# A change to a kernel

A Trainium2 kernel in raw Bass. Each change is traced through the code before it is run; then its result is given, and at the end why.

## The inputs

From the reference program:

~~~python
D_MODEL = 1024
BATCH = 1
SEQ = 256
DEPTH = 1
DEC_BATCH = 1
DEC_SEQ = 256
PAST_LEN = 128
N_MOD = 6
D_SGU = D_MODEL
CHUNK = 128
SGU_HEADS = D_SGU // 128
SGU_HEAD_DIM = D_SGU // SGU_HEADS
D_POOL = D_MODEL
POOL_WINDOWS = (2, 4, 8, 16)
POOL_GROUPS = len(POOL_WINDOWS)
POOL_GROUP_DIM = D_POOL // POOL_GROUPS
N_BRANCH = 2
D_IN = 2 * D_SGU + D_POOL + N_BRANCH * D_MODEL
N_GROUPS = 4
EXPERTS_PER_GROUP = 8
N_EXPERTS = N_GROUPS * EXPERTS_PER_GROUP
TOP_K = 2
D_EXPERT = D_MODEL // 2
EXPERT_BLOCK = 128
ALPHA = (2.0 * DEPTH) ** 0.25
BETA = (8.0 * DEPTH) ** -0.25
LN_EPS = 1e-5
kernel_name = "hybrid_sgu_pool_hmoe_encoder"
_drawn_inputs = setup_inputs
def setup_inputs(seed: int = 0) -> dict:
    key = jax.random.key(seed)
    ks = jax.random.split(key, 32)
    def nrm(k, shape, scale):
        return jax.random.normal(k, shape, jnp.float32) * scale
    L, D = DEPTH, D_MODEL
    return {
        "x_prompt": nrm(ks[0], (BATCH, SEQ, D), 1.0),
        "x_sample": nrm(ks[1], (DEC_BATCH, DEC_SEQ, D), 1.0),
        "c_prompt": nrm(ks[2], (BATCH, D), 1.0),
        "c_sample": nrm(ks[3], (DEC_BATCH, D), 1.0),
        "w_mod": nrm(ks[4], (L, D, N_MOD * D), 0.5 * D ** -0.5),
        "b_mod": nrm(ks[5], (L, N_MOD * D), 0.01),
        "w_in": nrm(ks[6], (L, D, D_IN), D ** -0.5),
        "b_in": nrm(ks[7], (L, D_IN), 0.01),
        "w_spatial": nrm(ks[8], (L, SGU_HEADS, CHUNK, CHUNK), CHUNK ** -0.5),
        "b_spatial": 1.0 + nrm(ks[9], (L, SGU_HEADS, CHUNK), 0.1),
        "sgu_g": 1.0 + nrm(ks[10], (L, D_SGU), 0.05),
        "sgu_b": nrm(ks[11], (L, D_SGU), 0.01),
        "w_pool": nrm(ks[12], (L, POOL_GROUPS, POOL_GROUP_DIM, POOL_GROUP_DIM), POOL_GROUP_DIM ** -0.5),
        "pool_scale": 1.0 + nrm(ks[13], (L, D_POOL), 0.05),
        "w_branch_a": nrm(ks[14], (L, D_SGU, D), D_SGU ** -0.5),
        "w_branch_b": nrm(ks[15], (L, D_POOL, D), D_POOL ** -0.5),
        "w_out": nrm(ks[16], (L, D, D), BETA * D ** -0.5),
        "ln1_g": 1.0 + nrm(ks[17], (L, D), 0.05),
        "ln1_b": nrm(ks[18], (L, D), 0.01),
        "w_router_group": nrm(ks[19], (L, D, N_GROUPS), D ** -0.5),
        "b_router_group": nrm(ks[20], (L, N_GROUPS), 0.01),
        "w_router_expert": nrm(ks[21], (L, D, N_EXPERTS), D ** -0.5),
        "b_router_expert": nrm(ks[22], (L, N_EXPERTS), 0.01),
        "w_exp_gate": nrm(ks[23], (L, N_EXPERTS, D, D_EXPERT), D ** -0.5),
        "w_exp_up": nrm(ks[24], (L, N_EXPERTS, D, D_EXPERT), D ** -0.5),
        "w_exp_down": nrm(ks[25], (L, N_EXPERTS, D_EXPERT, D), BETA * D_EXPERT ** -0.5),
        "ln2_g": 1.0 + nrm(ks[26], (L, D), 0.05),
        "ln2_b": nrm(ks[27], (L, D), 0.01),
    }
def setup_inputs(seed=0):
    import zlib
    import numpy as np
    out = dict(_drawn_inputs(seed))
    spreads = {}
    factors = {'b_mod': 8.0,
     'b_in': 8.0,
     'b_spatial': 8.0,
     'sgu_g': 22.994,
     'sgu_b': 64.0,
     'pool_scale': 8.0,
     'ln1_b': 5.219,
     'b_router_group': 57.491,
     'b_router_expert': 51.264,
     'ln2_b': 6.241}
    for name, (base, spread) in spreads.items():
        noise = np.random.default_rng([zlib.crc32(name.encode()), seed]).standard_normal(out[name].shape)
        drawn = base * np.exp(spread * noise) if base else spread * noise
        out[name] = __import__('jax').numpy.asarray(drawn.astype(out[name].dtype))
    for name, factor in factors.items():
        out[name] = (out[name] * factor).astype(out[name].dtype)
    return out
~~~

## The kernel

This version passes the check below. Parts that the changes do not touch are left out, as marked.

~~~python
import concourse.bass as bass
from concourse import mybir
from contextlib import ExitStack
from functools import partial
D = 1024
REQ = 2
SEQ = 256
TOK = REQ * SEQ
KC = D // 128
TILES = TOK // 128
HALF = 64
D_IN = 5 * D
NEXP = 32
# ... lines 14 to 17 left out
CAP = 64
ASSIGN = 2 * TOK
FURTHER = ASSIGN // CAP
LAST_ROW = (NEXP + FURTHER) * CAP
ROUNDS = NEXP + FURTHER + 8
WINDOWS = (2, 4, 8, 16)
ALPHA = 2.0 ** 0.25
EPS = 1e-5
# ... lines 26 to 32 left out
def hybrid_encoder(nc, x_prompt, x_sample, c_prompt, c_sample, w_mod, b_mod, w_in, b_in, w_spatial,
# ... lines 34 to 40 left out
    round_y = nc.dram_tensor("round_y", (ROUNDS * CAP, D), f32).ap()
    ctx = ExitStack()
    with ctx:
        base = (nc.sbuf_base + 63) // 64 * 64
        def at(name, shape, dt, off):
            return nc.alloc_sbuf_tensor_at(name, shape, dt, offset=base + off)
        def sem(name):
            return ctx.enter_context(nc.semaphore(name))
        K = 1024
        SLOT = 48 * K
        R0 = 3 * SLOT
        S0 = R0 + 16 * K
# ... lines 53 to 71 left out
        wo_hi = [[at(f"wo_hi{c}{j}", [128, 2, 512], f32r, o) for j, o in enumerate(places)] for c, places in enumerate((
            [S0 + 9728 + 25088, S0 + 9728 + 29184, 2 * SLOT + 32 * K, 2 * SLOT + 36 * K], [32 * K + 4096 * j for j in range(4)]))]
        wo_lo = [at(f"wo_lo{c}", [128, KC, 512], f32r, SLOT + 16 * K * c) for c in range(2)]
        z_row = [at(f"z_row{i}", [128, D], f32, SLOT + (32 + 4 * i) * K) for i in range(2)]
        squares1 = at("squares1", [128, D], f32, SLOT + 40 * K)
# ... lines 77 to 91 stand in the diff
        wp_raw = at("wp_raw", [128, 4, 2, 256], f32, R0)
        bs_bc = at("bs_bc", [128, 8, 128], f32, R0 + 8 * K)
        res = at("res", [128, TILES, D], f32, R0)
        cst = at("cst", [128, C_END], f32, S0)
# ... lines 96 to 104 left out
        route_w = at("route_w", [128, 2, TILES], f32, S0 + 2432)
# ... lines 106 to 108 left out
        slots = at("slots", [128, CAP], f32, S0 + 2816)
        next_slots = at("next_slots", [128, CAP], f32, S0 + 2048)
        T0 = S0 + 9728
        P0 = T0 + 38912
# ... lines 113 to 120 stand in the diff
        wp_lo = at("wp_lo", [128, 2, 256], f32r, T0 + 6144)
        PADW = SEQ + 16
        zrow = at("zrow", [128, 512], f32, T0 + 4096)
        zpad = [at(f"zpad{i}", [128, REQ, PADW], f32, T0 + 8192 + 2176 * i) for i in range(2)]
# ... lines 125 to 132 left out
        h2_lo = [at(f"h2_lo{i}", [128, KC, 128], f32r, T0 + o) for i, o in enumerate((12288, 16384, 20480, 8192))]
# ... lines 134 to 139 left out
        onehot = at("onehot", [128, 2, TILES, NEXP], f32, T0 + 2432)
        both = at("both", [128, TILES + 1, NEXP], bf16, Q0 + 1760)
# ... lines 142 to 144 left out
        q1 = at("q1", [128, 16, TILES], f32, Q0 + 3680)
# ... lines 146 to 150 left out
        assert Q0 + 3936 + base <= nc.sbuf_usable_end
        x_by_expert = at("x_by_expert", [128, 4, KC, CAP], f32, T0 + 24576)
        x_by_pair = at("x_by_pair", [128, 4, 4, 2, CAP], f32, T0 + 24576)
        x_rows = at("x_rows", [128, 512], f32, S0 + 5632)
# ... lines 155 to 160 stand in the diff
        sel_x = at("sel_x", [128, TILES, 2, CAP], f32r, T0)
        yout = [at(f"yout{i}", [128, 512], f32, o) for i, o in enumerate((T0 + 2048, S0 + 3584, S0 + 5632))]
# ... lines 163 to 175 stand in the diff
        s_x = [sem(f"s_x{r}") for r in range(REQ)]
        s_ws = sem("s_ws")
# ... lines 178 to 193 left out
        s_out = sem("s_out")
# ... lines 195 to 215 left out
        act_sq = sem("act_sq")
# ... lines 217 to 224 left out
        act_res = sem("act_res")
        dve_c = sem("dve_c")
# ... lines 227 to 253 left out
        dve_sel = sem("dve_sel")
        pe_sel = sem("pe_sel")
        act_sel = sem("act_sel")
# ... lines 257 to 259 left out
        e_gu = [sem(f"e_gu{s}") for s in range(3)]
        e_half = sem("e_half")
        e_dn = [sem(f"e_dn{d}") for d in range(2)]
        y_st = [sem(f"y_st{s}") for s in range(3)]
        x_st = sem("x_st")
# ... lines 265 to 280 stand in the diff
        f_m = sem("f_m")
        f_o = sem("f_o")
        pool_f = sem("pool_f")
        block = ctx.enter_context(nc.Block())
# ... lines 285 to 292 left out
        class Chain:
            def __init__(self, e, s):
                self.e, self.s, self.n = e, s, 0
            def did(self, ins):
                ins.then_inc(self.s, 1)
                self.n += 1
                return self.n
            def sync(self):
                self.e.wait_ge(self.s, self.n)
# ... lines 302 to 317 left out
        def columns_of(e, kc):
            if e // 4 % 2 == 0:
                return x_by_expert[:, e % 4, kc, :]
# ... lines 321 to 326 stand in the diff
                if u >= 2:
                    sp.wait_ge(dve_wlo, 4 * (u - 1))
                sp.dma_start(raw[:, u % 2, :, :], unit_source(u)).then_inc(s_w[u % 2], 16)
            def load_mod(m):
                sp.wait_ge(pe_mod, m - 1)
                sp.dma_start(modraw[:, m % 2, :, :], mod_source(m)).then_inc(s_m[m % 2], 16)
            for r, x in enumerate((x_prompt, x_sample)):
                sp.dma_start(xin[:, 2 * r:2 * r + 2, :], x[0, :, :].rearrange("(i p) d -> p i d", p=128)).then_inc(s_x[r], 16)
            for m in range(KC):
                if m == 6:
                    sp.dma_start(raw[:, 0, :, 0:256], unit_source(0)[:, :, 0:256]).then_inc(s_wfirst, 16)
# ... lines 338 to 380 left out
            for e in range(3, NEXP - 2):
                if e == 3:
                    done = sp.value_load(tab[0:1, 1, 1:2], min_val=0, max_val=16)
                    for first, freed, loaded in ((0, gum_half, e_half), (2, m_sem["gum"], e_gu[0])):
                        sp.wait_ge(freed, 1)
                        sp.sem_inc(sp_go, 1)
                        sp.wait_ge(x_sem["gum"], done + 1)
                        sp.sem_inc(sp_go, 1)
                        for tile, w in ((gate_w[0], w_exp_gate), (up_w[0], w_exp_up)):
                            for k in (first, first + 4):
                                sp.dma_start(tile[:, k:k + 2, :], gate_src(w, 3)[:, k:k + 2, :]).then_inc(loaded, 16)
# ... lines 392 to 394 left out
            next_down(29, 1)
# ... lines 396 to 409 stand in the diff
            for i in range(2):
# ... lines 411 to 493 left out
            def store(y, turn, done, rows):
                row = turn * CAP
                pool.dma_start(round_y[bass.ds(row, rows), 0:512], y[0:rows, :]).then_inc(done, 16)
                pool.dma_start(round_y[bass.ds(row, rows), 512:1024], y[64:64 + rows, :]).then_inc(done, 16)
            def turns_of(e):
                more = pool.value_load(tab[0:1, 0, bass.ds(e, 1)], min_val=0, max_val=7)
                first = pool.value_load(tab[0:1, 1, bass.ds(e, 1)], min_val=0, max_val=FURTHER)
                return more, first
            def further_rounds(e, more, first):
                def store_further(r):
                    turn = pool.snap(e + 1 + first + r)
                    pool.wait_ge(x_sem["yo"], first + r + 2)
                    pool.sem_inc(pool_go, 1)
                    store(yout_x, turn, x_st, CAP)
                with pool.If(more > 0):
                    with pool.Fori(0, more) as r:
                        store_further(r)
            round_halves = round_y[:, :].rearrange("t (h n) -> (t h) n", h=2)
            def expert(e, s):
                more, first = turns_of(e)
                if e >= 2:
                    further_rounds(e, more, first)
                pool.wait_ge(m_sem["yo"], e + 1)
                pool.indirect_dma_start(round_halves, bass.IndirectOffsetOnAxis(store_row[:, e:e + 1], 0), yout[s][:, :], None,
                                        bounds_check=2 * LAST_ROW - 1, oob_is_err=False).then_inc(y_st[s], 16)
                if e < 2:
# ... lines 520 to 538 stand in the diff
                pool.tensor_tensor(y_second[i][:, :], y_second[i][:, :], ln2_bc[:, 1, :], ALU.add).then_inc(pool_f, 1)
        @block.tensor
        def _(pe):
            def mm(out, lhsT, rhs, start=True, stop=True):
                return pe.matmul(out, lhsT, rhs, start=start, stop=stop, skip_group_check=True)
            pe.wait_ge(s_param, 80)
            pe.transpose(COL[:, 0:64], prow[0:64, :], ident[0:64, 0:64]).then_inc(pe_pro, 1)
# ... lines 546 to 559 left out
            for i in range(TILES):
# ... lines 561 to 563 left out
                for kc in range(KC):
                    bank = B[2 * (i % 2) + kc // 4]
# ... lines 566 to 800 left out
            def h_transposes(hd, bank, sm):
                pe.sem_inc(pe_go, 1)
                view = hd[CAP:128, :].rearrange("c (p f) -> c f p", f=FC)
                for fc in range(FC):
                    x = pe.transpose(bank[:, CAP * fc:CAP * fc + CAP], view[:, fc, :], ident[CAP:128, CAP:128])
                x.then_inc(sm["htr"], 1)
# ... lines 807 to 814 left out
                    selected_alone(1, B[2], slice(0, 4)).then_inc(m_sem["xs"], 1)
# ... lines 816 to 818 left out
                    selected(sel, B[2], 0).then_inc(m_sem["xs"], 1)
                    selected(sel, B[4], 1).then_inc(m_sem["xs"], 1)
# ... lines 821 to 829 left out
            def pair_begun(n):
                pe.wait_ge(m_sem["sl"], 4 + n // 4)
                pe.wait_ge(m_sem["xt"], 5 + n)
                chunk_selected(2 * (n % 4), range(TILES))
# ... lines 834 to 840 stand in the diff
                d = e % 2
                pe.wait_ge(m_sem["ht"], e + 1)
                pe.wait_ge(e_dn[d], 16 * (e // 2 + 1))
                if e == 0:
# ... lines 845 to 850 stand in the diff
                    x_transposes(x_rows, B[4]).then_inc(m_sem["xtr"], 1)
                down(hid_t, d, B[1], range(FC // 2, FC)).then_inc(m_sem["ym"], 1)
            def gate_up_landed(e):
# ... lines 854 to 856 left out
                pe.wait_ge(e_gu[s], 32 * (e // 3 + 1) + (32 if s == 0 and e >= 3 else 0))
            def main_gate_up(e):
                s = e % 3
                last = e == NEXP - 1
# ... lines 861 to 864 left out
                if e == 0:
                    pe.wait_ge(m_sem["xt"], 1)
                    gate_up(partial(columns_of, e), s, B[0], m_sem, halves=(m_sem["xt"], 2), order=(0, 1, 4, 5, 2, 3, 6, 7), half_done=gum_half)
# ... lines 868 to 878 stand in the diff
                main_transposes(e)
# ... lines 880 to 887 left out
            def rest(e):
                pairs = pairs_selected(e)
# ... lines 890 to 899 stand in the diff
                main_down(e)
# ... lines 901 to 903 left out
            def other_turns_ended(e):
                ahead = pe.value_load(tab[0:1, 1, e:e + 1], min_val=0, max_val=FURTHER)
                pe.wait_ge(x_sem["yo"], ahead + 1)
                pe.sem_inc(pe_go, 1)
            def expert(e):
                more = pe.value_load(tab[0:1, 0, bass.ds(e, 1)], min_val=0, max_val=7)
                parted(pe, f"pe_{e}", more)
                if e > 2:
                    rest(e - 1)
                main_gate_up(e)
                joined_again(pe, f"pe_{e}")
            def turns_of(e):
                more = pe.value_load(tab[0:1, 0, bass.ds(e, 1)], min_val=0, max_val=7)
                first = pe.value_load(tab[0:1, 1, bass.ds(e, 1)], min_val=0, max_val=16)
                return more, first
            def further_selected(turns, chosen, count):
                pe.wait_ge(dve_h2lo, TILES)
                pe.wait_ge(x_sem["yo"], turns + 1)
                pe.wait_ge(chosen, count)
                selected(sel_x, B[6], 0)
                selected(sel_x, B[7], 1).then_inc(x_sem["xs"], 1)
# ... lines 925 to 936 left out
                pe.wait_ge(x_sem["ht"], turns + 1)
# ... lines 938 to 944 left out
            def with_further(e):
# ... lines 946 to 968 left out
                with pe.If(more > 1):
# ... lines 970 to 987 stand in the diff
            for h in range(2):
                selected_alone(0, B[2 + h], slice(2 * h, 2 * h + 2)).then_inc(m_sem["xs"], 1)
# ... lines 990 to 994 left out
            for e in range(2):
# ... lines 996 to 1020 stand in the diff
                    with_further(e)
# ... lines 1022 to 1024 left out
        def _(act):
            def copy(out, in_, scale=1.0):
                return act.activation(out, in_, ACT.Copy, scale=scale)
# ... lines 1028 to 1052 left out
            for kc in H_ORDER:
                if kc == H_ORDER[0]:
                    act.wait_ge(dve_aff, 1)
                    for r in range(REQ):
                        x = act.activation(h_hi[:, kc, SEQ * r:SEQ * r + SEQ], n_t[:, kc, SEQ * r:SEQ * r + SEQ], ACT.Identity,
                                           scale=scale1p[:, kc, r:r + 1], bias=mod_t[:, 0, kc, r:r + 1])
# ... lines 1059 to 1213 left out
                act.wait_ge(m_sem["xs"], count)
                copy(x_rows[:, :], bank[:, :]).then_inc(m_sem["xr"], 1)
            for h in range(2):
                act.wait_ge(m_sem["xs"], h + 1)
# ... lines 1218 to 1227 left out
            def hid_columns(sm, bank, ht, n):
                act.wait_ge(sm["htr"], n + 1)
                copy(ht[:, :, :].rearrange("p f c -> p (f c)"), bank[:, 0:FC * CAP]).then_inc(sm["ht"], 1)
            def pair_columns(n):
                act.wait_ge(m_sem["xs"], 6 + n)
# ... lines 1233 to 1235 left out
            act.sem_inc(x_sem["yo"], 1)
            def turns_of(e):
                more = act.value_load(tab[0:1, 0, bass.ds(e, 1)], min_val=0, max_val=7)
                first = act.value_load(tab[0:1, 1, bass.ds(e, 1)], min_val=0, max_val=FURTHER)
                return more, first
            def further_rows(turns):
                act.wait_ge(x_sem["xs"], turns + 1)
                copy(x_rows_x[0:CAP, :], B[6][0:CAP, :])
                copy(x_rows_x[CAP:128, :], B[7][CAP:128, :]).then_inc(x_sem["xr"], 1)
            def further_round(turns):
                further_rows(turns)
                gate_silu(x_sem, B[4], sg_hid, turns, 1)
                hid_columns(x_sem, B[7], hid_t_x, turns)
            def main_silu(e):
                gate_silu(m_sem, B[0], sg_hid, e, 0)
# ... lines 1251 to 1259 stand in the diff
            def with_further(e):
                more, first = turns_of(e)
                further_rows(first)
                if e > 2:
                    columns_ended(e - 1)
                gate_silu(x_sem, B[4], sg_hid, first, 1)
                hid_columns(x_sem, B[7], hid_t_x, first)
# ... lines 1267 to 1286 left out
            def expert(e):
                more = act.value_load(tab[0:1, 0, bass.ds(e, 1)], min_val=0, max_val=7)
                parted(act, f"act_{e}", more)
                if e > 2:
                    columns_ended(e - 1)
                main_silu(e)
                joined_again(act, f"act_{e}")
            for e in range(2):
                first_experts(e)
            for e in range(2, NEXP):
# ... lines 1297 to 1334 stand in the diff
                    with_further(e)
# ... lines 1336 to 1338 left out
        def _(dve):
            ch = Chain(dve, dve_c)
            def link(ins):
                ch.did(ins)
                ch.sync()
# ... lines 1344 to 1657 left out
            def chosen_rows(out, column):
                return dve.tensor_tensor(out, slots_by_tile(TILES),
                                         slot_of[:, column, :].rearrange("p (i a) -> p i a", a=1).broadcast_to([128, TILES, CAP]), ALU.is_equal)
# ... lines 1661 to 1673 left out
            link(dve.tensor_reduce(q1[:, 14, :], q1[:, 2:6, :].rearrange("p g i -> p i g"), AX.X, ALU.add))
            dve.wait_ge(act_rt, 2 * TILES + 2)
            link(dve.tensor_scalar(q1[:, 15, :], q1[:, 12, :], 1.0, None, ALU.add))
# ... lines 1677 to 1684 stand in the diff
                link(dve.scalar_tensor_tensor(out=further, in0=cnt, scalar=float(CAP * k), in1=further, op0=ALU.is_gt, op1=ALU.add))
# ... lines 1686 to 1710 left out
            def turns_of(e):
                more = dve.value_load(tab[0:1, 0, bass.ds(e, 1)], min_val=0, max_val=7)
                first = dve.value_load(tab[0:1, 1, bass.ds(e, 1)], min_val=0, max_val=16)
                return more, first
# ... lines 1715 to 1727 left out
                dve.wait_ge(x_sem["yo"], turns + 1)
# ... lines 1729 to 1736 left out
                dve.wait_ge(x_sem["yo"], turns + 1)
# ... lines 1738 to 1744 left out
                dve.tensor_tensor(yout_x[:, :], B[5][:, :], yout_x[:, :], ALU.mult).then_inc(x_sem["yo"], 1)
# ... lines 1746 to 1752 left out
                dve.wait_ge(m_sem["xs"], 1 + first)
# ... lines 1754 to 1764 left out
            def gate_rows(e):
                s = e % 3
                if e >= 3:
                    dve.wait_ge(y_st[s], 16 * (e // 3))
                gate_of_slots(yout[s], dve_g, 2 * (e // 3 + 1) + 2 * e, side[:, 0, s:s + 1], side[:, 1, s:s + 1])
# ... lines 1770 to 1772 left out
            def out_rows(e):
                s = e % 3
                dve.wait_ge(m_sem["ym"], e + 1)
                dve.tensor_tensor(yout[s][:, :], B[1][:, :], yout[s][:, :], ALU.mult).then_inc(m_sem["yo"], 1)
            def rows_ended(e):
# ... lines 1778 to 1796 stand in the diff
                if e > 2:
# ... lines 1798 to 1805 left out
                further_out(first)
# ... lines 1807 to 1812 stand in the diff
                    hidden(e)
# ... lines 1814 to 1820 left out
                    chosen_pair(sel, slot_of[:, 2:4, :]).then_inc(m_sem["sl"], 1)
# ... lines 1822 to 1825 left out
                else:
                    dve.tensor_scalar(next_slots[:, :], slots[:, :], float(CAP), None, ALU.add).then_inc(dve_selx, 1)
                    hidden(e)
                    dve.wait_ge(m_sem["yo"], e)
                    gate_rows(e)
                    for half, bank in enumerate((B[2], B[4])):
                        dve.wait_ge(m_sem["xtr"], 4 + half)
                        columns_in(x_by_expert[:, 2:4, 4 * half:4 * half + 4, :], bank).then_inc(m_sem["xt"], 1)
# ... lines 1834 to 1839 left out
            def expert(e):
                more = dve.value_load(tab[0:1, 0, bass.ds(e, 1)], min_val=0, max_val=7)
                further_ahead(e)
# ... lines 1843 to 1848 stand in the diff
                first_experts(e)
# ... lines 1850 to 1921 stand in the diff
                    with_further(e)
# ... lines 1923 to 1963 left out
~~~

## The check

Each version is built for the chip and then run in the instruction-level simulator with its race detector on. The run must end, and the outputs must be finite and agree with the reference within bounds. A version can fail by a data race, a semaphore race, a deadlock, NaN or inf, wrong values, a read of memory that it has not written, or a refusal by the build. The simulator fills memory that was never written with NaN and refuses most reads of bytes that still belong to an earlier tile. The race detector takes semaphore waits and drains, with what follows from them, as order. Queue order serves between TensorE's matmuls and transposes, except in the row-tile case below; on another engine it does not order a compute instruction's write after an earlier compute instruction's read, whatever the distance. It also counts as data races, when nothing orders them, two engines on one PSUM bank and 32-partition quadrant, reads included; two matmuls from different row tiles of one tiling mode into one bank and quadrant; and two Pool instructions in which different Q7 cores both read or both write the same 16 partitions, the cores being counted from each operand's start partition. A wait on an engine's compute instruction covers its earlier compute instructions. Most reads of SBUF or PSUM bytes last written under another tensor's name are refused, padding included.

## Change 1, to the kernel above

~~~diff
--- before.py
+++ after.py
@@ -77,15 +77,13 @@
         gate1_bc = at("gate1_bc", [128, D], f32, S0 + 9728 + 8192)
         shift2_bc = at("shift2_bc", [128, D], f32, 2 * SLOT + 40 * K)
         scale2_bc = at("scale2_bc", [128, D], f32, 2 * SLOT + 44 * K)
-        ln2_bc = at("ln2_bc", [128, 2, D], f32, 2 * SLOT)
+        last_t = [at(f"last_t{j}", [128, TILES, 128], f32, 2 * SLOT + 2048 * j) for j in range(2)]
         y_first = [at(f"y_first{i}", [128, D], f32, 2 * SLOT + (8 + 4 * i) * K) for i in range(TILES)]
         y_second = [at(f"y_second{i}", [128, D], f32, 2 * SLOT + (24 + 4 * i) * K) for i in range(TILES)]
-        is_last = at("is_last", [128, TILES, CAP], f32, 8 * K)
-        scaling = at("scaling", [128, 2, 2, 128], f32, 10 * K)
-        sel_last = at("sel_last", [128, TILES, 2, CAP], f32, 12 * K)
-        last_t = at("last_t", [128, TILES, 128], f32, 14 * K)
-        squares = at("squares", [128, D], f32, 0)
+        ln2_bc = at("ln2_bc", [128, 2, D], f32, 0)
+        squares = at("squares", [128, 2, 512], f32, 8 * K)
         fin = at("fin", [128, 9, TILES], f32, S0 + 3200)
+        row_sum = at("row_sum", [128, 2], f32, S0 + 3360)
         eps_col = at("eps_col", [128, 1], f32, S0 + 3392)
         h32 = at("h32", [128, KC, TOK], f32, 0)
         n_t = at("n_t", [128, KC, TOK], f32, R0)
@@ -113,8 +111,8 @@
         store_row = at("store_row", [128, NEXP], u32, P0)
         n0 = at("n0", [128, NEXP], f32, P0 + 128)
         side = at("side", [128, 2, 4], f32, P0 + 256)
-        w_last = at("w_last", [128, TILES], f32, P0 + 288)
-        assert P0 + 304 + base <= nc.sbuf_usable_end
+        w_last = at("w_last", [128, 2, TILES], f32, P0 + 288)
+        assert P0 + 320 + base <= nc.sbuf_usable_end
         gate2_half = [at(f"gate2_half{r}", [128, 512], f32, o) for r, o in enumerate((T0 + 6144, S0 + 7680))]
         ws_t = at("ws_t", [128, 8, 128], f32, T0)
         wp_hi = at("wp_hi", [128, 2, 256], f32r, T0 + 4096)
@@ -155,6 +153,7 @@
         hid_t = at("hid_t", [128, FC, CAP], f32, S0 + 512)
         sel = at("sel", [128, TILES, 2, CAP], f32r, T0 + 32768)
         sel_group = at("sel_group", [128, TILES, 4, CAP], f32r, T0 + 32768)
+        sel_last = [at(f"sel_last{j}", [128, TILES, 2, CAP], f32, T0 + 32768 + 2048 * j) for j in range(2)]
         slot_of = at("slot_of", [128, NEXP, TILES], f32, S0 + 1536)
         hid_t_x = at("hid_t_x", [128, FC, CAP], f32, T0)
         sg_hid = at("sg_hid", [128, DE], f32, T0 + 36864)
@@ -163,13 +162,15 @@
         x_rows_x = at("x_rows_x", [128, 512], f32, T0)
         x_t_x = at("x_t_x", [128, 2, 4, CAP], f32, T0)
         yout_x = at("yout_x", [128, 512], f32, T0 + 4096)
-        B = [ctx.enter_context(nc.psum_tensor(f"bank{i}", [128, 512], f32)) for i in range(8)]
+        banks = ctx.enter_context(nc.psum_tensor("banks", [128, 8, 512], f32))
+        B = [banks[:, i, :] for i in range(8)]
         Z = B[0:2]
         TR = B[2:4]
         MX = B[4:6]
         MOD = B[6]
         COL = B[7]
         COLS = (B[7], B[3], B[2], B[1])
+        SUMS = ((6, 7), (2, 4), (0, 5), (3, 6))
         ident = cst[:, C_ID:C_ID + 128]
         ones = cst[:, C_ONE:C_ONE + 128]
         s_param = sem("s_param")
@@ -265,16 +266,19 @@
         m_sem = {n: sem("e_" + n) for n in ("sl", "xs", "xr", "xtr", "xt", "gum", "silu", "hid", "htr", "ht", "ym", "yo")}
         x_sem = {n: sem("x_" + n) for n in ("sl", "xs", "xr", "xtr", "xt", "gum", "silu", "hid", "htr", "ht", "ym", "yo")}
         dve_selx = sem("dve_selx")
-        f_g = [sem(f"f_g{i}") for i in range(TILES)]
+        f_second = [sem(f"f_second{i}") for i in range(TILES)]
+        f_first = [sem(f"f_first{i}") for i in range(TILES)]
         gum_half = sem("gum_half")
         sp_go = sem("sp_go")
         pe_go = sem("pe_go")
         pool_go = sem("pool_go")
         dve_g = sem("dve_g")
         dve_gx = sem("dve_gx")
-        f_s = sem("f_s")
+        f_open = sem("f_open")
+        f_base = sem("f_base")
+        f_rows = sem("f_rows")
+        f_sums = sem("f_sums")
         f_z = sem("f_z")
-        f_h = sem("f_h")
         f_x = sem("f_x")
         f_nb = sem("f_nb")
         f_u = sem("f_u")
@@ -321,6 +325,11 @@
             return x_by_pair[:, kc // 2, e % 4, kc % 2, :]
         def pairs_selected(e):
             return {2: (0, 1), 3: (2, 3)}.get(e, (e,) if 4 <= e < NEXP - 4 else ())
+        def both_halves(i):
+            a, b = SUMS[i]
+            return banks[:, a:b + 1:b - a, :]
+        def halves(row):
+            return row.rearrange("p (c n) -> p c n", c=2)
         @block.sync
         def _(sp):
             def load_unit(u):
@@ -396,14 +405,16 @@
             for e in (30, 31):
                 next_gate_up(e, e % 3)
                 next_down(e, e % 2)
-            for i, written, count in ((0, pool_f, 1), (2, f_o, 2), (1, pool_f, 2)):
+            for i, written, count in ((0, pool_f, 1), (1, pool_f, 2), (2, f_o, 1)):
                 sp.wait_ge(written, count)
                 for r, y in enumerate((y_prompt, y_sample)):
                     sp.dma_start(y[0, HALF * i:HALF * i + HALF, :], y_second[i][HALF * r:HALF * r + HALF, :]).then_inc(s_out, 16)
-            sp.wait_ge(f_o, 4)
             last = TILES - 1
-            sp.dma_start(y_prompt[0, HALF * last:HALF * last + HALF, :], y_second[last][0:HALF, :]).then_inc(s_out, 16)
-            sp.wait_ge(s_out, 32 * TILES)
+            for c in range(2):
+                sp.wait_ge(f_o, 2 + c)
+                part = slice(512 * c, 512 * c + 512)
+                sp.dma_start(y_prompt[0, HALF * last:HALF * last + HALF, part], y_second[last][0:HALF, part]).then_inc(s_out, 16)
+            sp.wait_ge(s_out, 32 * TILES + 32)
         @block.gpsimd
         def _(pool):
             ch = Chain(pool, pool_c)
@@ -520,19 +531,19 @@
                     further_rounds(e, more, first)
             for e in range(NEXP - 2):
                 expert(e, e % 3)
-            last_turns = turns_of(NEXP - 1)
+            for e in (NEXP - 2, NEXP - 1):
+                further_rounds(e, *turns_of(e))
             allx = pool.value_load(tab[0:1, 1, NEXP:NEXP + 1], min_val=0, max_val=FURTHER)
-            expert(30, 0)
-            further_rounds(NEXP - 1, *last_turns)
-            for k, uses in enumerate((11, 10, 10)):
-                pool.wait_ge(y_st[k], 16 * uses)
+            for k in range(3):
+                pool.wait_ge(y_st[k], 16 * 10)
             pool.wait_ge(x_st, 32 * allx + 16)
             pool.sem_inc(pool_go, 1)
+            pool.wait_ge(e_gu[1], 32 * 11)
             for i in range(TILES):
-                for j, y in enumerate((y_second, y_first)):
-                    pool.indirect_dma_start(y[i][:, :], None, round_y[0:LAST_ROW, :],
+                for j, (y, landed) in enumerate(((y_second[i], f_second[i]), (y_first[i], f_first[i]))):
+                    pool.indirect_dma_start(y[:, :], None, round_y[0:LAST_ROW, :],
                                             bass.IndirectOffsetOnAxis(pos_y[:, 1 - j, i:i + 1], 0),
-                                            bounds_check=LAST_ROW - 1, oob_is_err=False).then_inc(f_g[i], 16)
+                                            bounds_check=LAST_ROW - 1, oob_is_err=False).then_inc(landed, 16)
             pool.wait_ge(s_ln2, 32)
             for i in range(2):
                 pool.wait_ge(f_m, i + 1)
@@ -834,7 +845,21 @@
                 chunk_selected(2 * (n % 4) + 1, range(2))
             def pair_ended(n):
                 chunk_selected(2 * (n % 4) + 1, range(2, TILES)).then_inc(m_sem["xs"], 1)
+            def last_transposes():
+                pe.wait_ge(dve_sel, 2 * TILES)
+                for j, bank in enumerate((B[2], B[1])):
+                    if j == 1:
+                        pe.wait_ge(m_sem["yo"], NEXP - 3)
+                    for i in range(TILES):
+                        x = pe.transpose(bank[:, 128 * i:128 * i + 128], sel_last[j][:, i, :, :].rearrange("p a c -> p (a c)"), ident)
+                    x.then_inc(pe_sel, 1)
+            def opened(places):
+                for b in places:
+                    x = mm(B[b][:, :], h2_lo[0][:, 0, :], h2_lo[0][:, 0:4, :].rearrange("p k n -> p (k n)"))
+                x.then_inc(f_open, 1)
             def main_transposes(e):
+                if e == NEXP - 3:
+                    last_transposes()
                 pe.wait_ge(m_sem["hid"], e + 1)
                 h_transposes(sg_hid, B[3], m_sem)
             def main_down(e):
@@ -845,6 +870,8 @@
                     pe.wait_ge(act_rt, 2 * TILES + 1)
                 else:
                     pe.wait_ge(m_sem["yo"], e)
+                if e == NEXP - 3:
+                    pe.wait_ge(act_sel, 2)
                 down(hid_t, d, B[1], range(FC // 2))
                 if e == 1:
                     pe.wait_ge(m_sem["xr"], 5)
@@ -868,11 +895,6 @@
                 else:
                     pe.wait_ge(m_sem["xt"], 3 if e == 1 else 5 + 4 * (e // 4))
                     gate_up(partial(columns_of, e), s, B[0], m_sem, halves=(e_gu[s], 32 * (e // 3 + 1)) if last else None)
-                if last:
-                    pe.wait_ge(dve_sel, 6)
-                    for i in range(TILES):
-                        x = pe.transpose(B[2][:, 128 * i:128 * i + 128], sel_last[:, i, :, :].rearrange("p a c -> p (a c)"), ident)
-                    x.then_inc(pe_sel, 1)
             def first_experts(e):
                 main_gate_up(e)
                 select_next(e)
@@ -890,10 +912,8 @@
                 for n in pairs[0:1]:
                     pair_begun(n)
                 if e == NEXP - 2:
-                    pe.wait_ge(act_res, 1)
                     other_turns_ended(NEXP - 1)
-                    residual(1, 1)
-                    residual(3, 1)
+                    opened((6, 7, 2, 4, 5))
                 main_transposes(e)
                 for n in pairs[0:1]:
                     pair_ended(n)
@@ -970,18 +990,17 @@
                     with pe.Fori(1, more) as r:
                         further_round(e, pe.snap(first + r))
                 if e == NEXP - 1:
-                    pe.wait_ge(act_res, 1)
                     other_turns_ended(NEXP)
-                    residual(1, 1)
-                    residual(3, 1)
-            sums = ((B[6], B[7]), (B[2], B[4]), (B[0], B[3]), (B[1], B[5]))
-            def residual(i, c):
-                mm(sums[i][c][:, :], ident, res[:, i, 512 * c:512 * c + 512], start=True, stop=False)
-            def last_rows(i):
+                    opened((6, 7, 2, 4, 5))
+            def last_rows(j, i):
                 for c in range(2):
                     rows = slice(CAP * c, CAP * c + CAP)
-                    x = mm(sums[i][c][:, :], last_t[rows, i, :], yout[1][rows, :], start=False, stop=True)
-                x.then_inc(f_z, 1)
+                    x = mm(B[SUMS[i][c]][:, :], last_t[j][rows, i, :], yout[j][rows, :], start=False, stop=(j == 1))
+                return x
+            def last_sums(i):
+                for j in range(2):
+                    x = mm(B[1][:, i:i + 1], last_t[j][:, i, :], row_sum[:, j:j + 1], start=(j == 0), stop=(j == 1))
+                return x
             pe.wait_ge(act_h2, TILES)
             mm(B[0][:, 0:256], ident, cst[:, 0:256])
             pe.wait_ge(m_sem["sl"], 1)
@@ -996,25 +1015,28 @@
                 first_experts(e)
             for e in range(2, NEXP):
                 expert(e)
-            other_turns_ended(NEXP)
-            residual(0, 0)
-            residual(0, 1)
+            pe.wait_ge(f_base, 1)
+            last_rows(0, 0)
             main_transposes(NEXP - 1)
+            opened((0,))
             main_down(NEXP - 1)
-            pe.wait_ge(act_sel, 1)
+            opened((3,))
             pe.wait_ge(m_sem["yo"], NEXP)
-            last_rows(0)
-            residual(1, 0)
-            last_rows(1)
-            for i in (2, 3):
-                residual(i, 0)
-                if i == 2:
-                    residual(i, 1)
-                pe.wait_ge(f_g[i], 32)
-                for j, y in enumerate((y_first, y_second)):
-                    for c in range(2):
-                        mm(sums[i][c][:, :], scaling[:, j, i - 2, :], y[i][:, 512 * c:512 * c + 512], start=False, stop=False)
-                last_rows(i)
+            last_rows(1, 0).then_inc(f_z, 1)
+            pe.wait_ge(f_rows, 2)
+            last_sums(0)
+            last_sums(1).then_inc(f_sums, 1)
+            pe.wait_ge(f_base, 2)
+            last_rows(0, 1)
+            last_rows(1, 1).then_inc(f_z, 1)
+            last_sums(2)
+            last_sums(3).then_inc(f_sums, 1)
+            pe.wait_ge(f_base, 3)
+            last_rows(0, 2)
+            last_rows(1, 2).then_inc(f_z, 1)
+            pe.wait_ge(f_base, 5)
+            last_rows(0, 3)
+            last_rows(1, 3).then_inc(f_z, 1)
             pe.br("pe_end")
             for e in range(2, NEXP):
                 with nc.body(f"pe_{e}_further", parent=parted_at[f"pe_{e}"], valid_engines=[pe.engine]):
@@ -1251,9 +1273,11 @@
                 if e == NEXP - 1:
                     for j, row in enumerate((ln2_g, ln2_b)):
                         act.dma_start(ln2_bc[:, j, :], row[0, :].partition_broadcast(128)).then_inc(s_ln2, 16)
-                    act.wait_ge(pe_sel, 1)
-                    copy(last_t[:, :, :].rearrange("p i n -> p (i n)"), B[2][:, :]).then_inc(act_sel, 1)
             def columns_ended(e):
+                if e == NEXP - 3:
+                    for j, bank in enumerate((B[2], B[1])):
+                        act.wait_ge(pe_sel, j + 1)
+                        copy(last_t[j][:, :, :].rearrange("p i n -> p (i n)"), bank[:, :]).then_inc(act_sel, 1)
                 hid_columns(m_sem, B[3], hid_t, e)
                 for n in pairs_selected(e):
                     pair_columns(n)
@@ -1297,38 +1321,32 @@
                 expert(e)
             columns_ended(NEXP - 1)
             act.activation(fin[:, 4, 0:1], eps_col[:, :], ACT.Sqrt).then_inc(act_sq, 1)
-            def second_scaled(i):
-                act.wait_ge(f_g[i], 32)
-                copy(y_second[i][:, :], y_second[i][:, :], scale=route_w[:, 1, i:i + 1]).then_inc(f_s, 1)
-            def summed(i):
+            def row_sums(j):
+                act.wait_ge(m_sem["yo"], NEXP - 1 + j)
+                act.activation(squares[:, j, :], yout[j][:, :], ACT.Identity, accum_out=row_sum[:, j:j + 1]).then_inc(f_rows, 1)
+            def deviation(i):
+                act.wait_ge(f_x, i // 2 + 1)
                 act.wait_ge(f_z, i + 1)
-                for c in range(2):
-                    act.activation(y_first[i][:, 512 * c:512 * c + 512], sums[i][c][:, :], ACT.Identity,
-                                   accum_out=fin[:, c, i:i + 1]).then_inc(f_h, 1)
-            def deviation(i):
-                act.wait_ge(f_x, i + 1)
-                act.activation(squares[:, :], y_first[i][:, :], ACT.Square, bias=fin[:, 2, i:i + 1], accum_out=fin[:, 3, i:i + 1]).then_inc(act_sq, 1)
+                act.activation(squares[:, :, :], both_halves(i), ACT.Square, bias=fin[:, 8, i:i + 1], accum_out=fin[:, 3, i:i + 1]).then_inc(act_sq, 1)
                 act.wait_ge(act_sq, 4 * TILES + 4 + 2 * i)
                 act.activation(fin[:, 4, i:i + 1], fin[:, 3, i:i + 1], ACT.Sqrt, bias=eps_col[:, :], scale=1.0 / D).then_inc(act_sq, 1)
-            sums = ((B[6], B[7]), (B[2], B[4]), (B[0], B[3]), (B[1], B[5]))
-            def normed(i):
+            def scaled(i):
+                act.wait_ge(f_u, i + 1)
                 act.wait_ge(f_nb, 1)
-                for c in range(2):
-                    act.activation(sums[i][c][:, :], y_first[i][:, 512 * c:512 * c + 512], ACT.Identity,
-                                   scale=fin[:, 6, i:i + 1], bias=fin[:, 8, i:i + 1]).then_inc(f_u, 1)
-            second_scaled(0)
-            second_scaled(1)
+                copy(y_second[i][:, :], y_first[i][:, :], scale=fin[:, 6, i:i + 1]).then_inc(f_m, 1)
+            row_sums(0)
+            row_sums(1)
             deviation(0)
             deviation(1)
-            summed(2)
-            normed(0)
             deviation(2)
-            normed(1)
-            summed(3)
+            scaled(0)
             deviation(3)
-            act.wait_ge(f_o, 4)
+            scaled(1)
             last = TILES - 1
-            act.dma_start(y_sample[0, HALF * last:HALF * last + HALF, :], y_second[last][HALF:128, :]).then_inc(s_out, 16)
+            for c in range(2):
+                act.wait_ge(f_o, 2 + c)
+                part = slice(512 * c, 512 * c + 512)
+                act.dma_start(y_sample[0, HALF * last:HALF * last + HALF, part], y_second[last][HALF:128, part]).then_inc(s_out, 16)
             act.br("act_end")
             for e in range(2, NEXP):
                 with nc.body(f"act_{e}_further", parent=parted_at[f"act_{e}"], valid_engines=[act.engine]):
@@ -1677,8 +1695,11 @@
             link(dve.tensor_tensor(q1[:, 14, :], q1[:, 14, :], q1[:, 15, :], ALU.mult))
             link(dve.reciprocal(route_w[:, 0, :], q1[:, 14, :]))
             link(dve.tensor_tensor(route_w[:, 1, :], route_w[:, 0, :], q1[:, 12, :], ALU.mult))
-            link(dve.tensor_tensor(q1[:, 6:8, :], route_w[:, :, :], onehot[:, :, :, NEXP - 1], ALU.mult))
-            ch.did(dve.tensor_tensor(w_last[:, :], q1[:, 6, :], q1[:, 7, :], ALU.add))
+            for j in range(2):
+                ch.did(dve.tensor_tensor(q1[:, 6 + 2 * j:8 + 2 * j, :], route_w[:, :, :], onehot[:, :, :, NEXP - 2 + j], ALU.mult))
+            ch.sync()
+            for j in range(2):
+                ch.did(dve.tensor_tensor(w_last[:, j, :], q1[:, 6 + 2 * j, :], q1[:, 7 + 2 * j, :], ALU.add))
             further, upto, earlier = rounds[:, 0, :], rounds[:, 1, :], rounds[:, 2, :]
             link(dve.tensor_scalar(further, cnt, float(CAP), None, ALU.is_gt))
             for k in range(2, TOK // CAP):
@@ -1778,19 +1799,38 @@
                 gate_rows(e)
                 out_rows(e)
                 next_group(e)
-                if e == NEXP - 2:
+                if e == NEXP - 5:
                     chosen_last()
                 dve.wait_ge(m_sem["yo"], e + 1)
                 if e % 3 == 2 and e + 1 < NEXP:
                     sides(e + 1)
             def chosen_last():
-                chosen_rows(is_last[:, :, :], NEXP - 1).then_inc(dve_sel, 1)
-                dve.wait_ge(dve_sel, 1)
-                dve.tensor_tensor(sel_last[:, :, :, :], is_last[:, :, :].rearrange("p i (a c) -> p i a c", a=1).broadcast_to([128, TILES, 2, CAP]),
-                                  w_last[:, :].rearrange("p (i a c) -> p i a c", a=1, c=1).broadcast_to([128, TILES, 2, CAP]), ALU.mult).then_inc(dve_sel, 1)
+                dve.wait_ge(m_sem["xs"], 33)
                 for j in range(2):
-                    for i in (2, 3):
-                        dve.tensor_scalar(scaling[:, j, i - 2, :], ident, route_w[:, j, i:i + 1], None, ALU.mult).then_inc(dve_sel, 1)
+                    for i in range(TILES):
+                        e = NEXP - 2 + j
+                        dve.tensor_scalar(sel_last[j][:, i, :, :], slots[:, :].rearrange("p (a c) -> p a c", a=1).broadcast_to([128, 2, CAP]),
+                                          slot_of[:, e, i:i + 1], w_last[:, j, i:i + 1], ALU.is_equal, ALU.mult).then_inc(dve_sel, 1)
+            def second_added(i):
+                dve.wait_ge(f_second[i], 16)
+                link(dve.scalar_tensor_tensor(out=y_second[i][:, :], in0=y_second[i][:, :], scalar=route_w[:, 1, i:i + 1], in1=res[:, i, :],
+                                              op0=ALU.mult, op1=ALU.add))
+            def based(i):
+                dve.wait_ge(f_first[i], 16)
+                dve.scalar_tensor_tensor(out=both_halves(i), in0=halves(y_first[i][:, :]), scalar=route_w[:, 0, i:i + 1],
+                                         in1=halves(y_second[i][:, :]), op0=ALU.mult, op1=ALU.add, accum_out=fin[:, 0, i:i + 1]).then_inc(f_base, 1)
+            def based_half(i, c):
+                part = slice(512 * c, 512 * c + 512)
+                dve.wait_ge(f_first[i], 16)
+                dve.scalar_tensor_tensor(out=B[SUMS[i][c]][:, :], in0=y_first[i][:, part], scalar=route_w[:, 0, i:i + 1],
+                                         in1=y_second[i][:, part], op0=ALU.mult, op1=ALU.add, accum_out=fin[:, c, i:i + 1]).then_inc(f_base, 1)
+            def first_bases():
+                gate_rows(NEXP - 1)
+                dve.wait_ge(act_res, 1)
+                second_added(0)
+                dve.wait_ge(f_open, 1)
+                based(0)
+                second_added(1)
             def with_further(e):
                 more, first = turns_of(e)
                 further_columns(first)
@@ -1807,6 +1847,8 @@
                 with dve.If(more > 1):
                     with dve.Fori(1, more) as r:
                         further_round(e, dve.snap(first + r))
+                if e == NEXP - 1:
+                    first_bases()
                 hidden(e)
             def first_experts(e):
                 if e == 0:
@@ -1843,6 +1885,8 @@
                 parted(dve, f"dve_{e}", more)
                 if e > 2:
                     rows_ended(e - 1)
+                if e == NEXP - 1:
+                    first_bases()
                 hidden(e)
                 joined_again(dve, f"dve_{e}")
             for e in range(2):
@@ -1850,72 +1894,62 @@
             dve.wait_ge(m_sem["yo"], 2)
             for e in range(2, NEXP):
                 expert(e)
-            sums = ((B[6], B[7]), (B[2], B[4]), (B[0], B[3]), (B[1], B[5]))
-            def joined(i):
-                dve.wait_ge(f_g[i], 32)
-                dve.wait_ge(f_s, i + 1)
-                ch.did(dve.scalar_tensor_tensor(out=y_first[i][:, :], in0=y_first[i][:, :], scalar=route_w[:, 0, i:i + 1], in1=y_second[i][:, :],
-                                                 op0=ALU.mult, op1=ALU.add))
-            def summed(i):
+            def base_mean(i, c):
+                dve.wait_ge(f_base, 5 if c else i + 1)
+                if c:
+                    ch.did(dve.tensor_scalar(fin[:, 2, i:i + 1], fin[:, 0, i:i + 1], fin[:, 1, i:i + 1], -1.0 / D, ALU.add, ALU.mult))
+                else:
+                    ch.did(dve.tensor_scalar(fin[:, 2, i:i + 1], fin[:, 0, i:i + 1], -1.0 / D, None, ALU.mult))
+            def means(first):
+                pair = slice(first, first + 2)
+                dve.wait_ge(f_sums, first // 2 + 1)
+                ch.sync()
+                dve.scalar_tensor_tensor(out=fin[:, 8, pair], in0=B[1][:, pair], scalar=-1.0 / D, in1=fin[:, 2, pair],
+                                         op0=ALU.mult, op1=ALU.add).then_inc(f_x, 1)
+            def centred_gain(i, out):
+                dve.wait_ge(f_x, i // 2 + 1)
                 dve.wait_ge(f_z, i + 1)
-                ch.sync()
-                for c in range(2):
-                    part = y_first[i][:, 512 * c:512 * c + 512]
-                    ch.did(dve.scalar_tensor_tensor(out=part, in0=sums[i][c][:, :], scalar=1.0, in1=part, op0=ALU.mult, op1=ALU.add,
-                                                    accum_out=fin[:, c, i:i + 1]))
-                ch.sync()
-                mean(i)
-            def mean(i):
-                dve.tensor_scalar(fin[:, 2, i:i + 1], fin[:, 0, i:i + 1], fin[:, 1, i:i + 1], -1.0 / D, ALU.add, ALU.mult).then_inc(f_x, 1)
-            def inverses():
-                var, inv, tmp = fin[:, 5, 0:2], fin[:, 6, 0:2], fin[:, 7, 0:2]
-                dve.wait_ge(act_sq, 4 * TILES + 7)
-                ch.did(dve.tensor_scalar(var, fin[:, 3, 0:2], -0.5 / D, -0.5 * EPS, ALU.mult, ALU.add))
-                link(dve.reciprocal(inv, fin[:, 4, 0:2]))
+                dve.wait_ge(act_sq, 4 * TILES + 4 + 2 * i)
+                return dve.scalar_tensor_tensor(out=out, in0=both_halves(i), scalar=fin[:, 8, i:i + 1], in1=halves(ln2_bc[:, 0, :]),
+                                                op0=ALU.add, op1=ALU.mult)
+            def inverses(first):
+                pair = slice(first, first + 2)
+                var, inv, tmp = fin[:, 5, pair], fin[:, 6, pair], fin[:, 7, pair]
+                dve.wait_ge(act_sq, 4 * TILES + 7 + 2 * first)
+                ch.did(dve.tensor_scalar(var, fin[:, 3, pair], -0.5 / D, -0.5 * EPS, ALU.mult, ALU.add))
+                link(dve.reciprocal(inv, fin[:, 4, pair]))
                 link(dve.tensor_tensor(tmp, inv, inv, ALU.mult))
                 link(dve.tensor_tensor(tmp, tmp, var, ALU.mult))
-                link(dve.scalar_tensor_tensor(out=inv, in0=tmp, scalar=1.5, in1=inv, op0=ALU.add, op1=ALU.mult))
-                dve.tensor_tensor(fin[:, 8, 0:2], fin[:, 2, 0:2], inv, ALU.mult).then_inc(f_nb, 1)
-            def inverse(i):
-                var, inv, tmp = fin[:, 5, i:i + 1], fin[:, 6, i:i + 1], fin[:, 7, i:i + 1]
-                dve.wait_ge(act_sq, 4 * TILES + 5 + 2 * i)
-                ch.did(dve.tensor_scalar(var, fin[:, 3, i:i + 1], -0.5 / D, -0.5 * EPS, ALU.mult, ALU.add))
-                link(dve.reciprocal(inv, fin[:, 4, i:i + 1]))
-                link(dve.tensor_scalar(tmp, inv, inv, var, ALU.mult, ALU.mult))
-                ch.did(dve.tensor_scalar(inv, tmp, 1.5, inv, ALU.add, ALU.mult))
-                ch.sync()
-            def gain(i):
-                for c in range(2):
-                    dve.wait_ge(f_u, 2 * i + c + 1)
-                    x = dve.tensor_tensor(y_second[i][:, 512 * c:512 * c + 512], sums[i][c][:, :], ln2_bc[:, 0, 512 * c:512 * c + 512], ALU.mult)
-                x.then_inc(f_m, 1)
-            def centred_gain(i):
-                dve.wait_ge(f_h, 2 * (i - 1))
-                mean(i)
-                dve.wait_ge(f_x, i + 1)
-                for c in range(2):
-                    ch.did(dve.scalar_tensor_tensor(out=sums[i][c][:, :], in0=sums[i][c][:, :], scalar=fin[:, 2, i:i + 1],
-                                                    in1=ln2_bc[:, 0, 512 * c:512 * c + 512], op0=ALU.add, op1=ALU.mult))
-            def scaled_bias(i):
-                for c in range(2):
-                    dve.scalar_tensor_tensor(out=y_second[i][:, 512 * c:512 * c + 512], in0=sums[i][c][:, :], scalar=fin[:, 6, i:i + 1],
-                                             in1=ln2_bc[:, 1, 512 * c:512 * c + 512], op0=ALU.mult, op1=ALU.add).then_inc(f_o, 1)
-            gate_rows(NEXP - 1)
+                dve.scalar_tensor_tensor(out=inv, in0=tmp, scalar=1.5, in1=inv, op0=ALU.add, op1=ALU.mult).then_inc(f_nb, 1)
+            based(1)
+            second_added(2)
+            dve.wait_ge(f_open, 2)
+            based(2)
+            second_added(3)
+            for i in range(3):
+                base_mean(i, 0)
             out_rows(NEXP - 1)
-            joined(0)
-            summed(0)
-            joined(1)
-            summed(1)
-            inverses()
+            dve.wait_ge(f_open, 3)
+            based_half(3, 0)
+            means(0)
             dve.wait_ge(s_ln2, 32)
-            centred_gain(2)
-            gain(0)
-            inverse(2)
-            scaled_bias(2)
-            gain(1)
-            centred_gain(3)
-            inverse(3)
-            scaled_bias(3)
+            centred_gain(0, halves(y_first[0][:, :])).then_inc(f_u, 1)
+            based_half(3, 1)
+            base_mean(3, 1)
+            means(2)
+            centred_gain(1, halves(y_first[1][:, :])).then_inc(f_u, 1)
+            inverses(0)
+            ch.did(centred_gain(2, both_halves(2)))
+            ch.did(centred_gain(3, both_halves(3)))
+            inverses(2)
+            dve.wait_ge(f_nb, 2)
+            ch.sync()
+            dve.scalar_tensor_tensor(out=halves(y_second[2][:, :]), in0=both_halves(2), scalar=fin[:, 6, 2:3], in1=halves(ln2_bc[:, 1, :]),
+                                     op0=ALU.mult, op1=ALU.add).then_inc(f_o, 1)
+            for c in range(2):
+                part = slice(512 * c, 512 * c + 512)
+                dve.scalar_tensor_tensor(out=y_second[3][:, part], in0=B[SUMS[3][c]][:, :], scalar=fin[:, 6, 3:4], in1=ln2_bc[:, 1, part],
+                                         op0=ALU.mult, op1=ALU.add).then_inc(f_o, 1)
             dve.br("dve_end")
             for e in range(2, NEXP):
                 with nc.body(f"dve_{e}_further", parent=parted_at[f"dve_{e}"], valid_engines=[dve.engine]):
~~~

### Trace

1. The hunks, in order.
- SBUF: `last_t[0..1]` at `2*SLOT`, `ln2_bc` at 0, `squares` at 8K, new `row_sum`, `w_last` doubled, `sel_last[0..1]` at `T0+32768`.
- PSUM: one tensor `banks`; `SUMS = ((6, 7), (2, 4), (0, 5), (3, 6))`.
- Semaphores: `f_second`, `f_first`, `f_open`, `f_base`, `f_rows`, `f_sums` replace `f_g`, `f_s`, `f_h`.
- `both_halves`, `halves`: views.
- SP: new `f_o` counts, `s_out` total 160.
- Pool: expert 30 is no longer stored; the gathers come earlier.
- PE: `last_transposes` (banks 2, 1), `opened`, `last_rows(j, i)`, `last_sums` (bank 1).
- ACT: `last_t` copies, `row_sums`, `deviation` from PSUM, `scaled`, split output DMA.
- DVE: `w_last`, `chosen_last` at expert 27, `first_bases`, new tail.

2. Space and overlaps. S0 = 163840, T0 = 173568, P0 = 212480, so P0+320 = 212800. The Trainium skill, "SBUF — State Buffer", gives 224 KiB per partition less a 16 KiB scratch: 229376 − 16384 = 212992, so at most 192 bytes remain. The exact `base` is not printed. `fin` ends at S0+3344, `row_sum` spans 3360 to 3368, `eps_col` starts at 3392. The two `last_t` end at `2*SLOT+4096`, below `y_first[0]` at +8K. All disjoint.

3. Views. `both_halves(3)` is `banks[:, 3:7:3, :]`, banks 3 and 6; `both_halves(2)` is `0:6:5`, banks 0 and 5. The steps stay inside the 4096-element row. Each new DVE instruction has at most one PSUM tensor input and writes f32. Pool touches no PSUM.

4. `sel_last` covers the 4096 bytes of `sel_group`. Is the last read of `sel_group` finished? `pairs_selected` ends at n = 27, and `pair_columns(n)` waits for `xs` ≥ 6+n, which is 33. `chosen_last` has `dve.wait_ge(m_sem["xs"], 33)`, which orders the overwrite. It makes 8 increments of `dve_sel`, matching `2 * TILES`.

5. `last_transposes` in `rest(29)`. Bank 2: `main_gate_up(30)` has waited `xt` ≥ 5+28 = 33, one past the count `pair_begun(27)` awaits, so the last pair's copy has ended. Bank 1: `yo` ≥ 29 is `out_rows(28)`. ACT copies each bank after `pe_sel`, and `main_down(29)` holds on `act_sel` ≥ 2 before writing bank 1. No access is left loose here.

6. Pool. Stores now cover experts 0 to 29, ten per slot, so `y_st[k]` reaches 160. `e_gu[1]` reaches 32·(31//3+1) = 352 = `32 * 11`. `gate_rows(30)` and `gate_rows(31)` wait for 160 each, also reached. Open question: expert 30's main round is no longer written to `round_y`, and no hunk changes `pos_y`. The lines that compute `pos_y`, and those placing the down weights, are left out.

7. Can `first_bases` deadlock? It precedes `hidden(31)` and needs `f_second[0]`, `f_first[0]` and `f_open` ≥ 1. The gathers need `yo` ≥ 30, the further stores and expert 31's weights; none depends on `hidden(31)`. On the plain path `opened((6, 7, 2, 4, 5))` comes in `rest(30)`, before `pe.wait_ge(f_base, 1)`. `f_open` then reaches 2 after `hid` ≥ 32 and 3 after `ht` ≥ 32. `f_base` counts 1, 2, 3 for `based(0..2)` and 4, 5 for the halves. `based_half(3, 1)` needs `f_z` ≥ 1 and `act_sq` ≥ 20, which PE and ACT give before PE waits for `f_base` ≥ 5. Every wait is reachable.

8. Other counts. `act_sq`: the first Square is 4·TILES+4 = 20 as before; `inverses(0)` waits 23, `inverses(2)` waits 27, the last Sqrt. `f_o` reaches 3. `s_out`: six DMAs, plus two on SP and two on ACT, 160 = `32 * TILES + 32`.

9. Accumulation. The Trainium skill, "PSUM — Partial Sum Buffer", states that engine writes leave the written-bits alone and that a matmul without the first flag adds where they are set. `opened` sets them over whole banks, DVE seeds after `f_open`, and `last_rows` adds with `start=False`. In `last_rows` the two row tiles go to different banks. Bank 6 gets row tile 0 for tile 0 and row tile 64 for tile 3, joined through `f_z` ≥ 1, DVE and `f_base` ≥ 5. The arithmetic holds.

10. Bank 1 in the tail. PE order:
- `last_sums(0)`, `last_sums(1).then_inc(f_sums, 1)`
- `pe.wait_ge(f_base, 2)`, two `last_rows` for tile 1
- `last_sums(2)`, `last_sums(3)`, writing `B[1][:, 2:3]` and `B[1][:, 3:4]`.

DVE `means(0)` waits `f_sums` ≥ 1 and reads `B[1][:, 0:2]` on all 128 partitions, then increments `f_x`. Does anything place PE's write of columns 2 and 3 after that read? The only PE wait in between is `f_base` ≥ 2, given by `based(1)`, which DVE issues long before `means(0)`. PE never waits on `f_x`. In the other direction, `means(0)` waits for `f_sums` ≥ 1, not 2, and its earlier wait `f_open` ≥ 3 comes from a matmul ahead of all `last_sums`. The same PSUM page states that disjoint columns of one bank and quadrant still collide. PE's write and DVE's read of bank 1 are therefore unordered, on every schedule and for any input.

11. Bank 6, shared by tiles 0 and 3. `centred_gain(0, ...)` reads `both_halves(0)`, banks 6 and 7, and increments `f_u`. The next DVE instruction, `based_half(3, 1)`, writes `B[6][:, :]`, and its only wait is `dve.wait_ge(f_first[i], 16)`. There is no wait on `f_u` and no chain sync between them. The check does not accept queue order for a write after a read on DVE, so this is a second unordered pair. ACT's Square on bank 6 is covered only up to `centred_gain(0)`, by `act_sq` ≥ 20.

12. Remaining places. `row_sums(j)` waits `yo` ≥ 31+j before reading `yout[j]`, and PE waits `f_rows` ≥ 2. The Square that rewrites `squares` follows through `f_x`, `f_sums`, `f_rows`. `centred_gain(i)` reads its banks after ACT's Square by `act_sq` ≥ 20+2i. `centred_gain(0)` overwrites `y_first[0]` after `f_z` ≥ 1, which follows `f_base` ≥ 1. `scaled(i)` waits `f_u` and `f_nb`. `fin[:, 2]` and `fin[:, 8]` are written before their reads, by `ch.sync()` and `f_x`. `opened` reads `h2_lo[0]`, whose writers are left out.

13. Weighing. No printed line points to a build refusal or a deadlock. Two faults are certain from printed lines: the bank 1 conflict between `last_sums(2)` and `means(0)`, met first, and the write after read on bank 6 just behind it. The unstored rows of expert 30 could bring NaN or an unwritten read slightly earlier, but that hangs on unprinted lines and ranks below. The forecast is a data race, reported on PSUM bank 1.

Verdict before the run: it fails with a data race (chance of passing: 3 in 100).

### Result

The version failed with a data race.

~~~text
PsumBankConflict: PSUM bank conflict (core 0): DVE READ(banks) and the earlier PE WRITE(banks) both use PSUM bank 1, partitions 0-31, and nothing orders them: the earlier instruction is PE instruction #3366 and engine DVE is only synchronized with PE instructions through #3358.
Prior Instruction I-7339 :  PE Matmult out=[dt.float32@banks_set+515:[[4096, 128], [1, 1]]] in=[dt.float32@row_sum_113_set+1:[[2, 128], [1, 1]], dt.float32@last_t1_101_set+384:[[512, 128], [1, 128]]] start_tensor_calc=False stop_tensor_calc=True tile_size=(128, 128) tile_position=(0, 0)  update:S[f_sums]++1
Current Instruction I-18138 : DVE TensorScalarPtr wait:S[dve_c]>=176 out=[dt.float32@fin_112_set+32:[[36, 128], [1, 2]]] in=[dt.float32@banks_set+512:[[4096, 128], [1, 2]], -0.0009765625, dt.float32@fin_112_set+8:[[36, 128], [1, 2]]] op0=AluOpType.mult reverse0=False op1=AluOpType.add reverse1=False apply_transpose=False is_tensor_scalar_addr=False is_scalar_tensor_tensor=True is_tensor_tensor_scan=False negate_second_output=False  update:S[f_x]++1
~~~

## Trying a fix

Step 10 found it: PE #3366 is `last_sums(2)` or `last_sums(3)` writing `banks_set+515`, unordered with `means(0)` reading `banks_set+512`. PE must wait for `f_x`. Step 11's bank 6 pair is the same slip on DVE and needs `f_u`.

~~~diff
--- before.py
+++ after.py
@@ -1030,4 +1030,5 @@
             last_rows(0, 1)
             last_rows(1, 1).then_inc(f_z, 1)
+            pe.wait_ge(f_x, 1)
             last_sums(2)
             last_sums(3).then_inc(f_sums, 1)
@@ -1935,4 +1936,5 @@
             dve.wait_ge(s_ln2, 32)
             centred_gain(0, halves(y_first[0][:, :])).then_inc(f_u, 1)
+            dve.wait_ge(f_u, 1)
             based_half(3, 1)
             base_mean(3, 1)
~~~

`f_x` at 1 means that `means(0)` has read bank 1, and it needs only `f_sums` at 1, so PE cannot deadlock there. `f_u` at 1 ends the reads of banks 6 and 7 before bank 6 is seeded. No count changes. The remaining risk is hidden: wrong values or NaN from the unstored rows of expert 30, through unprinted `pos_y` lines. The ordering in the printed tail otherwise holds, so a pass is more likely than not. Chance of passing: 77 in 100.

The patched version passed the check.

The run confirms that the two waits suffice in this check; the patched version was not run on a chip. The first cures the bank 1 fault; no run tested the bank 6 wait alone. Given up: `last_sums(2)`, `last_sums(3)` and tile 2's `last_rows` can no longer overlap `means(0)`. Another place to mend is ahead of `f_sums`: issue all four `last_sums` before its first increment and let `means(2)` wait for 1. The try's "it needs only `f_sums` at 1" is too narrow: `means(0)` also stands behind DVE's earlier waits, among them `ym` at 32, `f_open` at 3 and the gathers. None of them depends on PE work after the new wait, so the conclusion holds. The cause's "`last_sums(2)` or `last_sums(3)`" is too wide: 515 is column 3, so `last_sums(3)`.

## Why change 1 failed

The rule comes from the Trainium skill, "PSUM — Partial Sum Buffer": two engines on one bank and quadrant collide even on disjoint columns. Before the change PE's next write to bank 1, `residual(3, 0)`, followed `pe.wait_ge(m_sem["yo"], NEXP)`, so after `out_rows(31)` had read the bank. On a chip, if the accesses overlap in time, the run ends with status 1004 and possibly wrong reads (not run).

The trace in hindsight. Step 10 decided it, by the real cause; step 13 named `last_sums(2)` for the report, and the run shows `last_sums(3)`, in the same unordered stretch.

Step 5 is false in "`main_gate_up(30)` has waited": `rest(29)` runs before `main_gate_up(30)`. The covering wait is in `main_gate_up(29)`, 5 + 4·(29//4) = 33, the same value.

The build settles step 2's space doubt. The patched version's pass settles step 6's doubt for this check: expert 30's unstored rows gave neither NaN nor wrong values, though the lines that handle them stay left out. Step 7's list of what `first_bases` needs is incomplete: it leaves out `act_res` ≥ 1, `f_second[1]` and the waits in `gate_rows(31)`. Its conclusion holds, since the patched version ran to its end. Steps 2, 6, 7 and 12 rested partly on left-out lines. Step 11's pair follows from the code, but no run reported it: the failing run stopped before it, and the patch closed it together with the first. Step 11 is wrong to say that ACT's Square is covered "only up to `centred_gain(0)`": DVE's wait for `act_sq` ≥ 20 also orders the Square before the later `based_half(3, 1)`.

To carry over. When a change writes results into one PSUM bank in two batches and another engine reads the first batch early, check that a wait separates that read from the second batch. Disjoint columns of one bank and quadrant give no protection.
